# A change to a kernel

A Trainium2 kernel in raw Bass. Each change is traced through the code before it is run; then its result is given, and at the end why.

## The inputs

From the reference program:

~~~python
D_MODEL = 1024
BATCH = 1
SEQ = 256
DEPTH = 2
DEC_BATCH = 8
DEC_SEQ = 1
PAST_LEN = 2048
PAGE_SIZE = 128
N_LAYERS_A = (DEPTH + 1) // 2
N_LAYERS_B = DEPTH // 2
DN_HEADS = 8
DN_DK = 128
DN_DV = 128
DN_QK_W = DN_HEADS * DN_DK
DN_V_W = DN_HEADS * DN_DV
CONV_WIDTH = 4
CONV_CH = 2 * DN_QK_W + DN_V_W
CHUNK = 64
POOL_WINDOWS = (2, 4, 8, 16)
POOL_GROUPS = len(POOL_WINDOWS)
POOL_W = D_MODEL
POOL_GW = POOL_W // POOL_GROUPS
POOL_BUF = max(POOL_WINDOWS) - 1
N_MEM = 256
X_HEADS = 4
X_DH = 128
X_W = X_HEADS * X_DH
D_FF = 2816
N_EXPERTS = 8
TOP_K = 2
D_FF_EXPERT = 3584
A_IN_W = CONV_CH + DN_V_W + 2 * DN_HEADS + X_W
A_MIX_W = DN_V_W + X_W
B_IN_W = POOL_W + X_W
B_MIX_W = POOL_W + X_W
EPS = 1e-6
kernel_name = "hybrid_deltanet_pool_memxattn_decode_step"
_drawn_inputs = setup_inputs
def setup_inputs(seed: int = 0) -> dict:
    key = jax.random.key(seed)
    ks = iter(jax.random.split(key, 40))
    def nrm(shape, scale):
        return jax.random.normal(next(ks), shape, jnp.float32) * scale
    def gain(shape):
        return 1.0 + nrm(shape, 0.1)
    na, nb = N_LAYERS_A, N_LAYERS_B
    return {
        'x_prompt': nrm((BATCH, SEQ, D_MODEL), 1.0),
        'x_sample': nrm((DEC_BATCH, DEC_SEQ, D_MODEL), 1.0),
        'state_dn': nrm((na, DEC_BATCH, DN_HEADS, DN_DK, DN_DV), 0.1),
        'state_dn_conv': nrm((na, DEC_BATCH, CONV_WIDTH - 1, CONV_CH), 1.0),
        'state_pool': nrm((nb, DEC_BATCH, POOL_BUF, POOL_W), 1.0),
        'cache_mem_k': nrm((DEPTH, DEC_BATCH, N_MEM, X_HEADS, X_DH), 1.0),
        'cache_mem_v': nrm((DEPTH, DEC_BATCH, N_MEM, X_HEADS, X_DH), 1.0),
        'mem_prompt': nrm((BATCH, N_MEM, D_MODEL), 1.0),
        'a_norm1': gain((na, D_MODEL)),
        'a_w_in': nrm((na, D_MODEL, A_IN_W), D_MODEL ** -0.5),
        'a_conv_w': nrm((na, CONV_WIDTH, CONV_CH), CONV_WIDTH ** -0.5),
        'a_a_log': jnp.log(jax.random.uniform(next(ks), (na, DN_HEADS), jnp.float32, 1.0, 16.0)),
        'a_dt_bias': -4.0 + nrm((na, DN_HEADS), 0.5),
        'a_o_norm': gain((na, DN_DV)),
        'a_w_out': nrm((na, A_MIX_W, D_MODEL), A_MIX_W ** -0.5),
        'a_norm2': gain((na, D_MODEL)),
        'a_ffn_wi': nrm((na, D_MODEL, 2 * D_FF), D_MODEL ** -0.5),
        'a_ffn_wo': nrm((na, D_FF, D_MODEL), D_FF ** -0.5),
        'b_norm1': gain((nb, D_MODEL)),
        'b_w_in': nrm((nb, D_MODEL, B_IN_W), D_MODEL ** -0.5),
        'b_pool_w': nrm((nb, POOL_GROUPS, POOL_GW, POOL_GW), POOL_GW ** -0.5),
        'b_pool_scale': gain((nb, POOL_W)),
        'b_w_out': nrm((nb, B_MIX_W, D_MODEL), B_MIX_W ** -0.5),
        'b_norm2': gain((nb, D_MODEL)),
        'b_router': nrm((nb, D_MODEL, N_EXPERTS), D_MODEL ** -0.5),
        'b_moe_wi': nrm((nb, N_EXPERTS, D_MODEL, 2 * D_FF_EXPERT), D_MODEL ** -0.5),
        'b_moe_wo': nrm((nb, N_EXPERTS, D_FF_EXPERT, D_MODEL), D_FF_EXPERT ** -0.5),
        'm_norm': gain((DEPTH, D_MODEL)),
        'm_w_k': nrm((DEPTH, D_MODEL, X_W), D_MODEL ** -0.5),
        'm_w_v': nrm((DEPTH, D_MODEL, X_W), D_MODEL ** -0.5),
        'final_norm': gain((D_MODEL,)),
    }
def setup_inputs(seed=0):
    import zlib
    import numpy as np
    out = dict(_drawn_inputs(seed))
    spreads = {}
    factors = {}
    for name, (base, spread) in spreads.items():
        noise = np.random.default_rng([zlib.crc32(name.encode()), seed]).standard_normal(out[name].shape)
        drawn = base * np.exp(spread * noise) if base else spread * noise
        out[name] = __import__('jax').numpy.asarray(drawn.astype(out[name].dtype))
    for name, factor in factors.items():
        out[name] = (out[name] * factor).astype(out[name].dtype)
    return out
~~~

## The kernel

This version passes the check below. Parts that the changes do not touch are left out, as marked.

~~~python
from contextlib import ExitStack
import numpy as np
import concourse.bass as bass
from concourse import mybir
F32 = mybir.dt.float32
F32R = mybir.dt.float32r
I32 = mybir.dt.int32
ALU = mybir.AluOpType
ACT = mybir.ActivationFunctionType
AX = mybir.AxisListType.X
P = 128
D = 1024
KD = D // P
SEQ, NS = 256, 8
T = SEQ + NS
H = 8
NCH = SEQ // P
CW = 4
CT = 24
PRE = CW - 1 + SEQ + CW * NS
ACTW = PRE - (CW - 1)
S0 = SEQ + CW - 1
XH = 4
# ... lines 24 to 32 left out
SG, SL = 3, 32
C = SG * SL
# ... lines 35 to 41 left out
ARENA = DRAW * DCH + DSET * 2 * DCH
WREG = 28672
# ... lines 44 to 51 left out
assert RSTART % UCH == 0 and RSTART % XCH == 0
UP_SEM = [0, 1, 2, 3, 4, 5, 6, 14, 7, 8, 9, 10, 11, 12, 13, 15]
LOADS = [3] * RDOWN + [2] * (RUP - RDOWN)
# ... lines 55 to 60 stand in the diff
    SPREADS += [("y", lv, 0)] + [("turn", lv - 1, 1)] * (lv > 1) + [("turn", 0, 0), ("turn", 0, 1)] * (lv == 1)
    SPREADS += [("spread", lv, 0)] * (lv < LV - 1) + [("y", lv, 1)]
    SPREADS += [("turn", lv, 0), ("spread", lv, 1)] * (lv < LV - 1)
ON_ACT = {step: i + 1 for i, step in enumerate(SPREADS)}
ROWS_OUT = [("spread", 0, 0), ("masked", 0, 0), ("spread", 0, 1), ("masked", 0, 1)]
for lv in range(1, LV):
# ... lines 67 to 79 left out
AOUT_BANK = [1, 0, 2, 3, 4, 5, 6, 7]
OUT_BANK = [0, 1] + [6, 7] * 3
OUT_ORDER = [6, 7, 4, 5, 8, 9, 10, 11, 2, 3, 0, 1]
OUT_NEED = [2, 3, 4, 5, 6, 6, 6, 6, 7, 8, 9, 10]
DENSE = [(kind, i) for kind, n, _, _ in KINDS for i in range(n)]
ND = len(DENSE)
AT = {c: n for n, c in enumerate(DENSE)}
WIDTH = {kind: w for kind, _, w, _ in KINDS}
SPLIT = {kind: x for kind, _, _, x in KINDS}
HALVED = [n for n, (kind, _) in enumerate(DENSE) if SPLIT[kind]]
TURN = {n: q for q, n in enumerate(HALVED)}
# ... lines 91 to 100 left out
GON = 64
# ... lines 102 to 104 left out
GN = GDT + H
def build(nc, ins, outs):
    ctx = ExitStack()
    with ctx:
# ... lines 109 to 113 left out
        gains = sb("gains", GN)
# ... lines 115 to 123 left out
        sb("weights", WREG + 32)
        def at(name, off, n, dt):
            return nc.alloc_sbuf_tensor_at(name, [P, n], dt, offset=base + 4 * off)
        ring = at("ring", 0, WREG, F32)
# ... lines 128 to 130 left out
        PP = [ctx.enter_context(nc.psum_tensor(f"PP{i}", [P, 1024], F32)) for i in range(4)]
        def bank(b):
            return PP[b // 2][:, (b % 2) * 512:(b % 2) * 512 + 512]
# ... lines 134 to 143 left out
        def cut(buf, at, n):
            return buf[:, at:at + n]
        arena = ARENA
# ... lines 147 to 153 left out
        meml = [at(f"meml{i}", arena + 4096 * i + 2048, 2048, F32R) for i in range(2)]
        cath = [at("cath0", arena, 12 * T, F32R)]
        catl = [at("catl0", arena + 12 * T, 12 * T, F32R)]
        hidh = at("hidh", arena, FT * T, F32R)
        hidl = at("hidl", arena + FT * T, FT * T, F32R)
        uh = [None, at("uh1", arena + 2 * FT * T, KD * T, F32R)]
        ul = [None, at("ul1", arena + 2 * FT * T + KD * T, KD * T, F32R)]
# ... lines 161 to 167 stand in the diff
        T64b = cut(ring, arena + 5280, 1024)
        T64 = [cut(ring, arena + 5280 + 512 * c, 512).rearrange("p (x j) -> p x j", j=64) for c in range(2)]
        GEN = 1056 + 3168 + 4 * 1024 + 648 + 8100
# ... lines 171 to 174 left out
        gen = gat_("gen", 0, GEN)
# ... lines 176 to 183 left out
        cat = cut(gen, 1056, 12 * T).rearrange("p (m c) -> p m c", m=12)
# ... lines 185 to 187 left out
        SC = 8968
        SCN = GEN - SC
        memT = cut(gen, 1056, KD * NM).rearrange("p (k t) -> p k t", k=KD)
        sq = cut(gen, SC, KD * T)
        rt = cut(gen, SC + 2112, 264)
# ... lines 193 to 213 left out
        Ub = [cut(gen, SC + 1024, 1024), cut(ubuf, 0, 1024)]
        vtok = [cut(gen, SC + 2048, 1024), cut(ring, 2048, 1024)]
        ktail = [cut(gen, SC + 3072, 1024), cut(gen, 0, 1024)]
        wrow = [cut(gen, 4224, 1024), cut(ubuf, 1024, 1024)]
        Sb = cut(gen, SC + 5840, 1024)
# ... lines 219 to 225 stand in the diff
        kq = cut(gen, DS, 128).rearrange("p (n c) -> p n c", c=2)
        v64 = cut(gen, DS + 128, 64)
        kqd = cut(gen, DS + 192, 64)
        t64 = cut(gen, DS + 256, 64)
        u64 = cut(gen, DS + 320, 64)
        qku = cut(gen, DS + 384, 64)
        krow = cut(gen, DS + 448, 128)
        kqrow = cut(gen, DS + 704, 128)
        own16 = cut(gen, DS + 1728, 16)
# ... lines 235 to 241 stand in the diff
        poolbuf = cut(gen, SC + 5240, KD * NS * PW)
        pbuf = [cut(gen, o, 2 * PCOL).rearrange("p (m c) -> p m c", m=2) for o in (SC + 5240, 5280)]
        pd = [cut(gen, o, 2 * T).rearrange("p (m c) -> p m c", m=2) for o in (SC + 7552, 8320)]
        pst = cut(ring, arena, 8 * 135)
# ... lines 246 to 272 left out
        first, far = (cut(gen, 6380 + 24 * i, 24) for i in range(2))
# ... lines 274 to 290 left out
        cG, cnG, cdl, ceG, ctail, ceGl, lnb = (cut(small, 328 + 16 * i, 16) for i in range(7))
# ... lines 292 to 304 left out
        def s(name):
            if name not in names:
                names[name] = sem(name)
            return names[name]
# ... lines 309 to 320 left out
        def dense_high(a, n):
            x, q = arrived(a, n), TURN[n]
            if q >= DSET:
                name, count = read_by(HALVED[q - DSET])
                a.wait_ge(s(name), count)
            a.activation(halves(n)[0], x, ACT.Copy).then_inc(s("d_hi"), 1)
        def dense_low(v, n):
            v.wait_ge(s("d_hi"), TURN[n] + 1)
            high, low = halves(n)
            v.tensor_tensor(low, draw[n % DRAW][:, 0:WIDTH[DENSE[n][0]]], high.bitcast(F32), ALU.subtract)\
                .then_inc(s("d_lo"), 1)
        def up_of(c):
            return cut(ring, (RSTART + c % RUP * UCH) % WREG, UCH)
        def down_of(j):
            return cut(ring, (RSTART + j * XCH) % WREG, XCH)
        def cache_of(x):
            return cut(ring, ARENA + x * 2048, 2048)
        def state_part(k, g):
            r = k // 2
# ... lines 340 to 346 stand in the diff
            return b.rearrange("p (x j) -> p x j", j=32)
        def heads128(b):
            return b.rearrange("p (x j) -> p x j", j=P)
        @block.sync
        def _(sp):
# ... lines 352 to 354 left out
            sp.dma_start(gains[:, :], ins["gains"]).then_inc(s("memory_loaded"), 16)
# ... lines 356 to 464 left out
            sp.wait_ge(s("state_stored0"), 32)
# ... lines 466 to 469 left out
        def _(pool):
# ... lines 471 to 488 left out
            for i in range(NST + 1):
                pool.wait_ge(s("ain_mm"), 9 + i)
                pool.dma_start(step_rows[i].rearrange("p (j n) -> p j n", j=4), zrow[0:C].unsqueeze(1).to_broadcast([C, 4, 256]))\
# ... lines 492 to 499 stand in the diff
                    ins_.then_inc(s("faded_late"), 1)
            pool.wait_ge(s("dl_dt"), H)
            for b in (Ub[0], Ub[1], *Yw):
                pool.memset(b, 0.0).then_inc(s("diag_zero"), 1)
# ... lines 504 to 512 stand in the diff
                    ins_ = pool.tensor_copy(heads128(Ub[c])[quad(b), :, quad(b)], heads32(TU[c][:, 0:HALF])[quad(b)])
                ins_.then_inc(s("dl_ud"), 1)
            def cols64(m0):
                return act[:, m0:m0 + H, S0:S0 + CW * (NS - 1) + 1:CW].rearrange("p x b -> p b x")
            def sample_columns():
# ... lines 518 to 520 left out
                pool.tensor_copy(v64.rearrange("p (b x) -> p b x", x=H), cols64(16)).then_inc(s("sd_in"), 1)
            def sample_blocks():
                pool.wait_ge(s("sd_in"), 1)
                for c in range(2):
                    for g in range(4):
# ... lines 526 to 562 stand in the diff
            pool.memset(diag_b, 0.0).then_inc(s("diag_zero"), 1)
            pool.dma_start(poolbuf, ins["poolbuf"]).then_inc(s("poolbuf_loaded"), 16)
# ... lines 565 to 599 left out
        def _(a):
            own = [0]
            def link(ins_):
                own[0] += 1
                ins_.then_inc(s("act_own"), 1)
                a.wait_ge(s("act_own"), own[0])
# ... lines 606 to 712 left out
            def decays(c):
                a.wait_ge(s("dl_neg"), c + 1)
                for x in range(H):
                    a.activation(DT[c][:, x * P:(x + 1) * P], DT[c][:, x * P:(x + 1) * P], ACT.Exp,
                                 bias=cnG[:, c * H + x:c * H + x + 1]).then_inc(s("dl_dt"), 1)
            def diagonal(lv, c):
                a.wait_ge(s("dl_tu"), 2 * lv + c + 1)
                a.activation(heads128(Ub[c])[quad(2), :, quad(2)], heads32(TU[c][:, 0:HALF])[quad(2)], ACT.Copy).then_inc(s("dl_ev"), 1)
            def y_blocks(lv, c):
# ... lines 722 to 724 left out
                ins_.then_inc(s("dl_ev"), 1)
            def turned(lv, c):
                a.wait_ge(s("dl_tr"), 2 * lv + c + 1)
                a.activation(UC[c], bank(4 - 2 * c)[:, HALF:2 * HALF], ACT.Copy).then_inc(s("dl_ev"), 1)
            for t in range(36):
                if t == 33:
                    a.wait_ge(s("dl_tok"), 1)
                    a.activation(vtok[0], PP[1][:, :], ACT.Copy).then_inc(s("dl_vt"), 1)
                    a.wait_ge(s("coef_dif"), 1)
                    for dst, src in ((ceG, cG), (ctail, cdl), (ceGl, cgt[:, 0:16]), (sgb[:, 0:64], sgt[:, 0:64])):
                        a.activation(dst, src, ACT.Exp).then_inc(s("coef_exp"), 1)
                    decays(0)
                if t == 34:
# ... lines 738 to 747 stand in the diff
                a_evict(t)
                if t % 2:
                    next_high(AT["a_in", t // 2])
# ... lines 751 to 796 left out
            def half(b, g):
                return b[:, g * 512:(g + 1) * 512]
            def faded(k, parts=(0, 1)):
                for i in parts:
                    g = groups(k)[i]
                    for q in range(4):
                        n = 16 * (k // 2) + 4 * q + g
                        ins_ = a.activation(state[:, n * P:(n + 1) * P], state[:, n * P:(n + 1) * P], ACT.Copy, scale=sgb[:, n:n + 1])
                    ins_.then_inc(s("faded"), 1)
            y_blocks(3, 0)
            turned(2, 1)
            a.wait_ge(s("sd_mm"), 1)
            a.activation(kqrow, bank(6)[:, 0:P], ACT.Copy).then_inc(s("sd_row"), 1)
            a.wait_ge(s("sd_rows"), 1)
            a.activation(krow, bank(7)[:, P:2 * P], ACT.Copy).then_inc(s("sd_row"), 1)
# ... lines 812 to 818 stand in the diff
            y_blocks(4, 1)
            def key_quads(c):
                for b in (2, 3):
                    a.activation(heads128(Ub[c])[quad(b), :, quad(b)], heads32(TU[c][:, HALF:2 * HALF])[quad(b)], ACT.Copy)
            def first_half(c):
                a.wait_ge(s("dl_tu"), 2 * (LV - 1) + c + 1)
                for b in range(2):
                    a.activation(T64[c][quad(b), :, quad(b)], heads32(TU[c][:, 0:HALF])[quad(b)], ACT.Copy)
            def pair_rows(c):
                a.wait_ge(s("dl_y"), 2 * (LV - 1) + c + 1)
                a.activation(Y64[c], bank(5 - 2 * c)[:, 0:HALF], ACT.Copy).then_inc(s("dl_ev"), 1)
            def lower_pairs(c):
                a.wait_ge(s("dl_z"), 2 * LV + c + 1)
                a.activation(T64[c][quad(1), :, quad(0)], heads32(bank(4 - 2 * c)[quad(1), 0:HALF]), ACT.Copy, scale=-1.0)\
                    .then_inc(s("dl_ev"), 1)
            def half_rows(c):
                a.wait_ge(s("dl_y"), 2 * LV + c + 1)
                a.activation(Y128[c][64:128], bank(5 - 2 * c)[64:128, :], ACT.Copy).then_inc(s("dl_ev"), 1)
            pair_rows(0)
# ... lines 838 to 892 stand in the diff
            a.wait_ge(s("state_stored1"), 32)
            dense_high(a, AT["a_out", 1])
            def residual_norm(i, last, b):
                for t in range(KD):
                    tiles_ = last(t)
# ... lines 898 to 900 left out
                    a.activation(uh[i - 1][:, t * T:(t + 1) * T], h[:, t, :], ACT.Copy, scale=gains[:, b + t:b + t + 1])\
                        .then_inc(s("m_hi"), 1)
                    a.activation(sq[:, t * T:(t + 1) * T], h[:, t, :], ACT.Square).then_inc(s("norm_sq"), 1)
# ... lines 904 to 1001 left out
        def _(v):
            own = [0]
            def link(ins_):
                own[0] += 1
                ins_.then_inc(s("dve_own"), 1)
                v.wait_ge(s("dve_own"), own[0])
            m_lo = [0]
# ... lines 1009 to 1038 left out
            def memory_out(g):
# ... lines 1040 to 1043 left out
                else:
                    half, x = (i - 4) // 2, i % 2
# ... lines 1046 to 1202 left out
            def heads(b):
                return b.rearrange("p (m c) -> p m c", m=H)
# ... lines 1205 to 1226 left out
                v.tensor_tensor(PT[c], heads(PP[0][:, :]), heads(DT[c]), ALU.mult).then_inc(s("dl_pt"), 1)
# ... lines 1228 to 1237 left out
            def diagonal(lv, c):
                v.wait_ge(s("dl_tu"), 2 * lv + c + 1)
                v.tensor_copy(heads128(Ub[c])[quad(3), :, quad(3)], heads32(TU[c][:, 0:HALF])[quad(3)]).then_inc(s("dl_ym"), 1)
            def masked(c):
                if c:
                    v.wait_ge(s("ain_mm"), 36)
                v.tensor_tensor(steps[c].rearrange("p (l x j) -> p l x j", l=LV - 1, j=32),
                                heads32(bank(4 - 2 * c)[:, 0:HALF]).unsqueeze(1).to_broadcast([P, LV - 1, H, 32]),
                                step32.unsqueeze(2).to_broadcast([P, LV - 1, H, 32]), ALU.mult).then_inc(s("dl_ym"), 1)
# ... lines 1247 to 1261 left out
            def pair_blocks(c):
                v.wait_ge(s("dl_z"), 2 * LV + c + 1)
# ... lines 1264 to 1266 left out
                ins_.then_inc(s("dl_un"), 1)
            def half_blocks(c):
                v.wait_ge(s("dl_z"), 2 * LV + 2 + c + 1)
                v.tensor_scalar(heads128(Ub[c])[0:64, :, 64:128], bank(4 - 2 * c)[0:64, :].rearrange("p (x j) -> p x j", j=64),
                                -1.0, None, ALU.mult).then_inc(s("dl_un"), 1)
# ... lines 1272 to 1281 stand in the diff
                rk = bank(7)[:, 2 * P:3 * P].rearrange("p (g i c) -> p i g c", g=4, c=2)
                egs, bs = sgb[:, 0:64], sgb[:, 64:128]
                v.wait_ge(s("sd_rows"), 1)
                link(v.tensor_tensor(by_group(t64), rk[:, :, :, 0], by_group(egs), ALU.mult))
                link(v.tensor_tensor(u64, v64, t64, ALU.subtract))
# ... lines 1287 to 1291 left out
                v.tensor_tensor(cat[:, 0:H, SEQ:T].rearrange("p x b -> p b x"), as_bx(t64), as_bx(qku), ALU.add)\
                    .then_inc(s("sd_cat"), 1)
            v.wait_ge(s("conv_state"), 2)
            decay_mask(0)
            v.wait_ge(s("dl_tok"), 2)
            v.tensor_copy(vtok[1], PP[1][:, :]).then_inc(s("dl_vt"), 1)
# ... lines 1298 to 1328 left out
            diagonal(3, 1)
            y_blocks(4, 0)
            new_blocks(4, 0)
            y_blocks(4, 1)
# ... lines 1333 to 1351 stand in the diff
            def cat_low(k0, k1, cols):
                m_lo[0] += 1
                v.wait_ge(s("m_hi"), m_lo[0])
                lo, hi = (b.rearrange("p (k t) -> p k t", t=T) for b in (catl[0], cath[0]))
                v.tensor_tensor(lo[:, k0:k1, cols], cat[:, k0:k1, cols], hi[:, k0:k1, cols].bitcast(F32), ALU.subtract)\
                    .then_inc(s("m_lo"), 1)
# ... lines 1358 to 1389 stand in the diff
                for t in range(KD):
                    for n in range(chunks * t, chunks * (t + 1) - 1):
                        next_low(AT[CHUNKS[name], n])
                    v.wait_ge(s(f"{name}_mm"), chunks * (t + 1))
                    v.tensor_tensor(h[:, t, :], h[:, t, :], bank(banks[t])[:, 0:T], ALU.add).then_inc(s("h_new"), 1)
# ... lines 1395 to 1398 left out
            def scaled(i, t, g):
                m_lo[0] += 1
                v.wait_ge(s("m_hi"), m_lo[0])
                v.scalar_tensor_tensor(out=ul[i - 1][:, t * T:(t + 1) * T], in0=h[:, t, :], scalar=gains[:, g + t:g + t + 1],
                                       in1=uh[i - 1][:, t * T:(t + 1) * T].bitcast(F32), op0=ALU.mult, op1=ALU.subtract)\
                    .then_inc(s("m_lo"), 1)
# ... lines 1405 to 1413 left out
            def hidden_low(f):
                v.wait_ge(s("hid_hi"), f + 1)
                sl = slice(f * T, (f + 1) * T)
                v.tensor_tensor(hidl[:, sl], hidf[f % 2], hidh[:, sl].bitcast(F32), ALU.subtract).then_inc(s("hid_lo"), 1)
# ... lines 1418 to 1454 left out
            def pooled(n):
# ... lines 1456 to 1460 left out
                for j in range(g + 1):
                    sh, lo, dst = 1 << j, (2 << j) - 1, pbuf[j % 2]
# ... lines 1463 to 1645 left out
            def rows_out(st):
# ... lines 1647 to 1649 left out
                for h in range(2):
                    v.tensor_copy(yslot[0:2 * SL, 512 * h:512 * (h + 1)], z1[64 * h:64 * (h + 1), :])
                    v.wait_ge(s("y_part"), st * 2 + (h + 1))
                    half = yslot[2 * SL:C, 512 * h:512 * (h + 1)]
# ... lines 1654 to 1710 left out
        def _(t_):
# ... lines 1712 to 1719 left out
            def weights(n, nk):
                pe.wait_ge(s("d_lo"), TURN[n] + 1)
                return [x.rearrange("p (k c) -> p k c", k=nk) for x in halves(n)]
            def tile(out, w, col, moving, n, ks, first=True, last=True, ready=None):
                for i, (kw, km) in enumerate(ks):
                    if ready is not None:
                        pe.wait_ge(s("m_lo"), ready(i))
                    mm = split_product(out, [x[:, kw, col:col + P] for x in w],
                                       [x[:, km * n:(km + 1) * n] for x in moving],
                                       first and i == 0, last and i == len(ks) - 1)
                return mm
# ... lines 1731 to 1735 left out
            for g in range(16):
# ... lines 1737 to 1757 left out
                if i < 4:
                    mm = tile(bank(i)[:, 0:NM], w, (i % 2) * P, (memh[l], meml[l]), NM, square,
                              ready=first_ready if g == 0 else None)
# ... lines 1761 to 1906 left out
            def cols(c):
                return slice(c * P, (c + 1) * P)
            def head(x):
                return slice(x * P, (x + 1) * P)
# ... lines 1911 to 1919 left out
            def tokens(c, m0, out):
                for x in range(H):
                    mm = pe.transpose(out[:, head(x)], act[:, m0 + x, cols(c)], ident)
                mm.then_inc(s("dl_tok"), 1)
# ... lines 1924 to 1935 left out
                pe.wait_ge(s("dl_mt"), c + 1)
                blocks32(bank(4 - 2 * c)[:, 0:HALF], own, key_block(c)).then_inc(s("dl_z"), 1)
# ... lines 1938 to 1944 stand in the diff
                    pe.wait_ge(s("dl_ym"), ON_DVE["masked", 0, c])
                for x in range(H):
                    at_ = (lv - 1) * HALF + 32 * x
                    mm = pe.matmul(bank(5 - 2 * c)[quad(x % 4), x // 4 * P:x // 4 * P + P], steps[c][:, at_:at_ + 32], Ub[c][:, head(x)],
                                   start=True, stop=True)
                mm.then_inc(s("dl_y"), 1)
            def step_z(lv, c):
                pe.wait_ge(s("dl_ym"), ON_DVE["y", lv, c])
                pe.wait_ge(s("dl_ev"), max(ON_ACT["y", lv, c], ON_ACT["turn", lv - 1, c]))
# ... lines 1954 to 1965 left out
            def pair_y(c):
                pe.wait_ge(s("dl_tu"), 2 * (LV - 1) + c + 1)
                for x in range(H):
                    for b in (0, 2):
                        mm = pe.matmul(bank(5 - 2 * c)[quad(b + 1), quad(x)], MTb[c][quad(b), x * P + 32 * (b + 1):x * P + 32 * (b + 2)],
# ... lines 1971 to 1977 stand in the diff
                for x in range(H):
                    for b in (0, 2):
                        mm = pe.matmul(bank(4 - 2 * c)[quad(b), HALF + 32 * x:HALF + 32 * x + 32], Y64[c][quad(b + 1), quad(x)],
# ... lines 1981 to 1993 stand in the diff
                                   Ub[c][64:128, x * P + 64:(x + 1) * P], start=True, stop=True)
                mm.then_inc(s("dl_z"), 1)
            def outer(k):
                pe.wait_ge(s("sd_in"), k // 2 + 3)
                if k == 0:
                    pe.wait_ge(s("sd_cat"), 1)
                for i, g in enumerate(groups(k)):
                    if k:
                        pe.wait_ge(s("state_new"), 2 * k - 1 + i)
                    pe.matmul(bank(6 + i), krow[quad(g), :], ublk[k // 2][quad(g), :], start=True, stop=True).then_inc(s("sd_outer"), 1)
            pe.wait_ge(s("conv_silu"), 24)
            pe.wait_ge(s("l2_done"), 2 * H)
# ... lines 2006 to 2009 left out
            pe.wait_ge(s("dl_vt"), 1)
# ... lines 2011 to 2015 left out
            pe.wait_ge(s("dl_vt"), 2)
            gram(1, 8, PP[1])
            pe.wait_ge(s("dl_neg"), 2)
            pe.wait_ge(s("dl_dt"), 2 * H + 1)
# ... lines 2020 to 2039 left out
            pe.wait_ge(s("sd_in"), 2)
# ... lines 2041 to 2046 left out
            sample_sums(DBH // 2, DBH).then_inc(s("sd_mm"), 1)
# ... lines 2048 to 2055 left out
            pe.transpose(bank(7)[:, 2 * P:3 * P], kqrow, ident).then_inc(s("sd_mm"), 1)
# ... lines 2057 to 2060 left out
            step_z(4, 0)
            step_y(4, 1)
            pe.wait_ge(s("sd_u"), 1)
# ... lines 2064 to 2163 stand in the diff
                    .then_inc(s("norm_ss"), 1)
            base_f = base_a + 4
            for f in range(FT):
                w = [x.rearrange("p k (g c) -> p k g c", g=2) for x in weights(AT["wi", f], KD)]
# ... lines 2168 to 2171 left out
                for g in range(2):
                    if f == 0:
                        pe.wait_ge(s("h_new"), KD - 1 + g)
                    mm = tile(bank(2 * (f % 4) + g)[:, 0:T], [x[:, :, g, :] for x in w], 0, (uh[1], ul[1]), T, square,
                              ready=(lambda i: base_f + i + 1) if f == 0 and g == 0 else None)
# ... lines 2177 to 2192 left out
            def b_tile(t):
# ... lines 2194 to 2198 left out
                tile(bank(B_BANK[t])[:, 0:T], w, (t % 2) * P, (uh[2], ul[2]), T, square,
                     ready=(lambda i: base_b + i + 1) if t == 0 else None).then_inc(s("bin_mm"), 1)
# ... lines 2201 to 2265 left out
            for t in range(KD):
# ... lines 2267 to 2269 left out
                tile(bank(OUT_BANK[t])[:, 0:T], w, 0, (cath[1], catl[1]), T, [(k, k) for k in OUT_ORDER],
                     ready=(lambda i: base_o + OUT_NEED[i]) if t == 0 else None).then_inc(s("bout_mm"), 1)
# ... lines 2272 to 2363 left out
            for t in range(3):
                n = SL if t < 2 else NS
                for z, done, count in ((1, "xt_lo", 1), (0, "xt_hi", 2)):
                    if t == 0:
                        pe.wait_ge(s(done), count)
                    for x in range(2):
                        rows_ = slice(64 * x, 64 * x + 64)
# ... lines 2371 to 2375 left out
def kernel(**inputs):
# ... lines 2377 to 2398 left out
    J, I = i[:, None], i[None, :]
# ... lines 2400 to 2409 left out
    gains = np.concatenate([col(f["a_norm1"]), col(f["a_norm2"]), col(f["b_norm1"]), col(f["b_norm2"]),
# ... lines 2411 to 2428 left out
        "a_out": tiles(f["a_w_out"][0], P),
# ... lines 2430 to 2444 left out
    sent = {}
# ... lines 2446 to 2454 left out
    S = o["S"].reshape(P, H, P).transpose(1, 0, 2)[None, None]
# ... lines 2456 to 2463 left out
~~~

## The check

Each version is built for the chip and then run in the instruction-level simulator with its race detector on. The run must end, and the outputs must be finite and agree with the reference within bounds. A version can fail by a data race, a semaphore race, a deadlock, NaN or inf, wrong values, a read of memory that it has not written, or a refusal by the build. The simulator fills memory that was never written with NaN and refuses most reads of bytes that still belong to an earlier tile.

## Change 1, to the kernel above

~~~diff
--- before.py
+++ after.py
@@ -55,6 +55,9 @@
 GATHER_BANK = [4, 6, 7]
 EARLIER = [2, 2, 2, 2, 3, 3, 2] + [0] * 9
 LV = 5
+FADED_EARLY = [0, 1, 4, 6, 7]
+FADED_ACT = [2, 3, 5]
+PAIR_ROWS, LOWER_PAIRS, HALF_ROWS = (1, 3), (2, 5), (4, 6)
 HALF = H * 32
 SPREADS = [("spread", 0, 0), ("spread", 0, 1)]
 for lv in range(1, LV):
@@ -161,7 +164,7 @@
         assert 2 * FT * T + 2 * KD * T <= WREG - ARENA
         DT = [cut(ring, arena, 1024), cut(ring, 3072, 1024)]
         MTb = [cut(ring, arena + 1024, 1024), cut(ring, 0, 1024)]
-        kdec = cut(ring, 1024, 1024)
+        kd = cut(ring, 1024, 1024)
         UC = [cut(ring, arena + 3168 + 256 * c, 256) for c in range(2)]
         Y64 = [cut(ring, arena + 3680 + 256 * c, 256) for c in range(2)]
         Y128 = [cut(ring, arena + 4192 + 512 * c, 512) for c in range(2)]
@@ -219,7 +222,6 @@
         steps = [cut(ring, arena + 4192, 1024), Sb]
         Yw = [T64b, cut(ubuf, 1024, 1024)]
         qd = cut(gen, SC + 6864, 1024)
-        WT = cut(ring, 3072, 1024)
         PT = [DT[0].rearrange("p (x c) -> p x c", x=H), cat[:, 0:H, P:2 * P]]
         assert 6864 + 1024 <= SCN
         DS = SC + 4096
@@ -235,7 +237,7 @@
         kpad, upad = (cut(ring, arena + 6400 + 128 * i, 128) for i in range(2))
         assert 4096 + 1744 <= 5840 and 6400 + 256 <= CT * PRE
         urow = cut(gen, DS + 576, 128)
-        ublk = [cut(gen, DS + 704 + 512 * i, 512) for i in range(2)] + [cut(ring, arena + 2112 + 512 * i, 512) for i in range(2)]
+        ublk = [cut(gen, DS + 704 + 512 * i, 512) for i in range(2)] + [cut(ring, arena + CT * PRE + 2 * H * ACTW + 512 * i, 512) for i in range(2)]
         sil = [cut(gen, SC + 2640 + 264 * i, 264) for i in range(2)]
         hidf = [cut(gen, SC + 264 * i, 264) for i in range(2)]
         pin = cut(gen, SC, KD * PCOL).rearrange("p (m c) -> p m c", m=KD)
@@ -340,7 +342,6 @@
             return state[:, 16 * r * P:16 * (r + 1) * P].rearrange("p (q g c) -> p q g c", q=4, g=4)[:, :, g, :]
         def groups(k):
             return (2 * (k % 2), 2 * (k % 2) + 1)
-        FADES = 5
         def quad(b):
             return slice(32 * b, 32 * b + 32)
         def heads32(b):
@@ -492,8 +493,9 @@
                     .then_inc(s("rows_zeroed"), 16)
             pool.wait_ge(s("conv_state"), 2)
             store(outs["conv"], convio)
-            def faded(k):
-                for g in groups(k):
+            def faded(k, parts=(0, 1)):
+                for i in parts:
+                    g = groups(k)[i]
                     for q in range(4):
                         n = 16 * (k // 2) + 4 * q + g
                         ins_ = pool.tensor_scalar(state[:, n * P:(n + 1) * P], state[:, n * P:(n + 1) * P], sgb[:, n:n + 1], None, ALU.mult)
@@ -504,9 +506,6 @@
             pool.memset(kpad, 0.0)
             pool.memset(upad, 0.0).then_inc(s("diag_zero"), 1)
             pool.wait_ge(s("diag_zero"), 8)
-            pool.wait_ge(s("dl_dt"), 2 * H + 1)
-            pool.wait_ge(s("l2_done"), 2 * H)
-            pool.tensor_tensor(heads128(qd), act[:, 0:H, P:SEQ], heads128(qd), ALU.mult).then_inc(s("dl_ud"), 1)
             def diagonal(lv, c):
                 pool.wait_ge(s("dl_tu"), 2 * lv + c + 1)
                 for b in range(2):
@@ -526,37 +525,59 @@
                         pool.tensor_copy(kq_diag[:, 32 * g + c:32 * g + c + 130 * 15 + 1:130], kq[:, g:DBH:4, c])
                 pool.tensor_copy(kpad.rearrange("p (g c) -> p c g", g=4)[:, 0:16, :], kq[:, :, 0].rearrange("p (i g) -> p i g", g=4))
                 pool.tensor_tensor(kqd, kq[:, :, 0], kq[:, :, 1], ALU.mult).then_inc(s("sd_in"), 1)
-            pool.wait_ge(s("dl_ud"), 1)
             diagonal(0, 0)
             diagonal(0, 1)
-            pool.wait_ge(s("dl_ud"), 3)
+            pool.wait_ge(s("dl_ud"), 2)
             sample_columns()
             pool.wait_ge(s("sd_in"), 1)
             diagonal(1, 0)
-            pool.wait_ge(s("dl_ud"), 4)
+            pool.wait_ge(s("dl_ud"), 3)
             sample_blocks()
             pool.wait_ge(s("sd_in"), 2)
             diagonal(1, 1)
-            for lv in range(2, LV - 1):
-                for c in range(2):
-                    diagonal(lv, c)
+            pool.wait_ge(s("dl_ud"), 4)
+            pool.wait_ge(s("dl_dt"), 2 * H + 1)
+            pool.wait_ge(s("l2_done"), 2 * H)
+            pool.tensor_tensor(heads128(kd), act[:, H:2 * H, P:SEQ], heads128(qd), ALU.mult).then_inc(s("dl_ud"), 1)
+            pool.tensor_tensor(heads128(qd), act[:, 0:H, P:SEQ], heads128(qd), ALU.mult).then_inc(s("dl_ud"), 1)
+            pool.wait_ge(s("dl_ud"), 6)
+            diagonal(2, 0)
+            diagonal(2, 1)
+            diagonal(3, 0)
+            pool.wait_ge(s("dl_ud"), 9)
+            pool.wait_ge(s("sd_mm"), 1)
+            faded(0, (0,))
+            pool.wait_ge(s("faded_late"), 1)
+            diagonal(3, 1)
+            pool.wait_ge(s("dl_ud"), 10)
+            faded(0, (1,))
+            pool.wait_ge(s("faded_late"), 2)
             for c in range(2):
                 pool.wait_ge(s("dl_tu"), 2 * (LV - 1) + c + 1)
                 for b in range(2):
                     ins_ = pool.tensor_copy(heads128(Ub[c])[quad(b), :, quad(b)], heads32(TU[c][:, HALF:2 * HALF])[quad(b)])
                 ins_.then_inc(s("dl_ud"), 1)
-            pool.wait_ge(s("dl_ud"), 11)
+            pool.wait_ge(s("dl_ud"), 12)
             pool.wait_ge(s("sd_row"), 3)
             pool.wait_ge(s("sd_cat"), 1)
             for r in range(4):
                 pool.tensor_tensor(ublk[r].rearrange("p (n c) -> p n c", c=P), urow.unsqueeze(1).to_broadcast([P, 4, P]),
                                    own16[:, 4 * r:4 * r + 4].unsqueeze(2).to_broadcast([P, 4, P]), ALU.mult).then_inc(s("sd_in"), 1)
-            pool.wait_ge(s("sd_in"), 6)
-            for k in range(FADES, 8):
-                faded(k)
-            for i in range(4):
+            def sent(i):
                 pool.wait_ge(s("state_new"), 4 * (i + 1))
                 pool.dma_start(outs["state"][i], state[:, i * DCH:(i + 1) * DCH]).then_inc(s(f"state_stored{i // 2}"), 16)
+            faded(1)
+            faded(4)
+            sent(0)
+            faded(6)
+            sent(1)
+            faded(7)
+            pool.wait_ge(s("m_hi"), 3 * KD + 2)
+            lo, hi = (b.rearrange("p (k t) -> p k t", t=T) for b in (catl[0], cath[0]))
+            pool.tensor_tensor(lo[:, H:H + XH, :], cat[:, H:H + XH, :], hi[:, H:H + XH, :].bitcast(F32), ALU.subtract).then_inc(s("m_lo"), 1)
+            sent(2)
+            dense_low(pool, AT["a_out", 0])
+            sent(3)
             pool.wait_ge(s("S_done"), 2)
             pool.dma_start(outs["S"], Sb).then_inc(s("kv_S_stored"), 16)
             pool.wait_ge(s("kv_S_stored"), 80)
@@ -738,10 +759,6 @@
                     decays(1)
                     a.activation(qd, PP[0][:, :], ACT.Exp).then_inc(s("dl_dt"), 1)
                 if t == 35:
-                    a.wait_ge(s("dl_tok"), 3)
-                    for x in range(H):
-                        ins_ = a.activation(kdec[:, x * P:(x + 1) * P], PP[0][:, x * P:(x + 1) * P], ACT.Copy, scale=ceG[:, H + x:H + x + 1])
-                    ins_.then_inc(s("dl_vt"), 1)
                     a.wait_ge(s("diag_zero"), 8)
                     diagonal(0, 0)
                     diagonal(0, 1)
@@ -812,7 +829,6 @@
             diagonal(3, 0)
             y_blocks(3, 1)
             turned(3, 0)
-            faded(0, (0,))
             diagonal(3, 1)
             y_blocks(4, 0)
             turned(3, 1)
@@ -838,55 +854,47 @@
             first_half(0)
             a.wait_ge(s("sd_rows"), 2)
             a.activation(urow, bank(6)[:, P:2 * P], ACT.Copy).then_inc(s("sd_row"), 1)
+            lower_pairs(0)
             pair_rows(1)
-            lower_pairs(0)
             first_half(1)
-            lower_pairs(1)
-            faded(0, (1,))
             key_quads(0)
             half_rows(0)
+            lower_pairs(1)
             key_quads(1)
             half_rows(1)
-            faded(1)
             def solved(c):
                 for g in range(2):
                     a.wait_ge(s("dl_uu"), 2 * c + g + 1)
                     a.activation(half(wrow[c], g), bank(4 - 2 * c + g), ACT.Copy).then_inc(s("dl_u"), 1)
             cat_h = cath[0].rearrange("p (k t) -> p k t", t=T)
             parts = (slice(0, P), slice(P, T))
+            sqv = sq.rearrange("p (k t) -> p k t", t=T)
             def squares(c):
-                sqv = sq.rearrange("p (k t) -> p k t", t=T)
-                a.activation(sqv[:, :, parts[c]], cat[:, 0:H, parts[c]], ACT.Square).then_inc(s("on_sq"), 1)
+                a.wait_ge(s("dl_o"), c + 1)
+                a.activation(sqv[:, :, c * P:(c + 1) * P], heads128(PP[2 * c][:, :]), ACT.Square).then_inc(s("on_sq"), 1)
             def head_root(c):
                 a.wait_ge(s("on_mm"), 2 * c + 1)
-                a.activation(rt[:, parts[c]], bank(0)[:, 0:parts[c].stop - parts[c].start], ACT.Sqrt,
+                a.activation(rt[:, parts[c]], bank(4 - c)[:, 0:parts[c].stop - parts[c].start], ACT.Sqrt,
                              bias=epsc[:, 0:1], scale=1.0 / P).then_inc(s("head_rt"), 1)
+            faded(2)
             solved(0)
-            faded(2)
-            a.wait_ge(s("dl_tok"), 5)
-            for g in range(2):
-                a.activation(half(WT, g), bank(g), ACT.Copy, scale=-1.0).then_inc(s("dl_u"), 1)
             faded(3)
             a.wait_ge(s("dl_o"), 1)
-            a.activation(cat[:, 0:H, parts[0]], PP[0][:, :].rearrange("p (m c) -> p m c", m=H), ACT.Copy).then_inc(s("dl_cat"), 1)
-            a.wait_ge(s("dl_cat"), 1)
+            a.wait_ge(s("sd_cat"), 1)
+            a.activation(sqv[:, :, SEQ:T], cat[:, 0:H, SEQ:T], ACT.Square).then_inc(s("on_sq"), 1)
             squares(0)
+            faded(5, (0,))
+            head_root(0)
             solved(1)
-            head_root(0)
-            faded(4)
-            a.wait_ge(s("dl_o"), 2)
-            a.activation(cat[:, 0:H, SEQ - P:SEQ], PP[2][:, :].rearrange("p (m c) -> p m c", m=H), ACT.Copy).then_inc(s("dl_cat"), 1)
-            a.wait_ge(s("dl_cat"), NCH)
-            a.wait_ge(s("sd_cat"), 1)
-            squares(1)
+            faded(5, (1,))
             a.wait_ge(s("att_cat"), 2)
-            a.wait_ge(s("sd_outer"), 16)
             a.activation(cat_h[:, H:H + XH, :], cat[:, H:H + XH, :], ACT.Copy).then_inc(s("m_hi"), 1)
+            a.wait_ge(s("state_stored0"), 32)
+            dense_high(a, AT["a_out", 0])
             a.wait_ge(s("on_done"), 1)
             a.activation(cat_h[:, 0:H, parts[0]], cat[:, 0:H, parts[0]], ACT.Copy).then_inc(s("m_hi"), 1)
+            squares(1)
             head_root(1)
-            a.wait_ge(s("state_stored0"), 32)
-            dense_high(a, AT["a_out", 0])
             for i in range(2):
                 a.wait_ge(s("on_done"), 2 + i)
                 a.activation(cat_h[:, 4 * i:4 * i + 4, parts[1]], cat[:, 4 * i:4 * i + 4, parts[1]], ACT.Copy).then_inc(s("m_hi"), 1)
@@ -1272,10 +1280,10 @@
             def state_sum(k):
                 for i, g in enumerate(groups(k)):
                     v.wait_ge(s("sd_outer"), 2 * k + i + 1)
-                    if k < FADES:
-                        v.wait_ge(s("faded"), 2 * k + i + 1)
+                    if k in FADED_ACT:
+                        v.wait_ge(s("faded"), 2 * FADED_ACT.index(k) + i + 1)
                     else:
-                        v.wait_ge(s("faded_late"), 2 * (k - FADES) + i + 1)
+                        v.wait_ge(s("faded_late"), 2 * FADED_EARLY.index(k) + i + 1)
                     v.tensor_tensor(state_part(k, g), state_part(k, g), heads128(bank(6 + i)), ALU.add).then_inc(s("state_new"), 1)
             def sample_rows():
                 v.wait_ge(s("sd_mm"), 2)
@@ -1333,19 +1341,25 @@
             new_blocks(4, 1)
             triangle(0)
             pair_blocks(0)
+            state_sum(0)
             pair_blocks(1)
-            state_sum(0)
             key_rows(0)
             half_blocks(0)
+            state_sum(1)
             triangle(1)
             half_blocks(1)
-            state_sum(1)
             state_sum(2)
             parts = (slice(0, P), slice(P, T))
             def gated(c):
-                v.wait_ge(s("on_sq"), c + 1)
-                link(v.scalar_tensor_tensor(out=cat[:, 0:H, parts[c]], in0=z[:, :, parts[c]], scalar=gains[:, GON:GON + 1],
-                                            in1=cat[:, 0:H, parts[c]], op0=ALU.mult, op1=ALU.mult))
+                v.wait_ge(s("on_sq"), c + 2)
+                cols = slice(c * P, (c + 1) * P)
+                v.scalar_tensor_tensor(out=cat[:, 0:H, cols], in0=z[:, :, cols], scalar=gains[:, GON:GON + 1],
+                                       in1=heads(PP[2 * c][:, :]), op0=ALU.mult, op1=ALU.mult).then_inc(s("dl_cat"), 1)
+            def sample_gated():
+                v.wait_ge(s("on_sq"), 1)
+                cols = slice(SEQ, T)
+                v.scalar_tensor_tensor(out=cat[:, 0:H, cols], in0=z[:, :, cols], scalar=gains[:, GON:GON + 1],
+                                       in1=cat[:, 0:H, cols], op0=ALU.mult, op1=ALU.mult)
             def head_inverse(c):
                 v.wait_ge(s("head_rt"), c + 2)
                 v.reciprocal(rs[:, parts[c]], rt[:, parts[c]]).then_inc(s("head_inv"), 1)
@@ -1358,32 +1372,38 @@
             v.wait_ge(s("dl_ds"), 1)
             v.tensor_copy(Sb, PP[2][:, :]).then_inc(s("S_done"), 1)
             state_sum(3)
+            v.wait_ge(s("dl_tok"), 5)
+            v.tensor_tensor(vtok[1], vtok[1], PP[1][:, :], ALU.subtract).then_inc(s("dl_vt"), 1)
+            state_sum(4)
+            sample_gated()
             gated(0)
-            state_sum(4)
             head_inverse(0)
+            state_sum(5)
             v.wait_ge(s("on_mm"), 2)
+            v.wait_ge(s("dl_cat"), 1)
             v.tensor_tensor(cat[:, 0:H, parts[0]], cat[:, 0:H, parts[0]], heads(PP[0][:, :]), ALU.mult).then_inc(s("on_done"), 1)
-            state_sum(5)
             state_sum(6)
             gated(1)
+            head_inverse(1)
             state_sum(7)
-            cat_low(H, H + XH, slice(0, T))
-            head_inverse(1)
+            m_lo[0] += 1
+            v.wait_ge(s("m_lo"), m_lo[0])
             cat_low(0, H, parts[0])
             v.wait_ge(s("on_mm"), 4)
+            v.wait_ge(s("dl_cat"), 2)
             tail_ = T - P
             for i in range(2):
                 ev = cat[:, 0:H, parts[1]].rearrange("p (r j) t -> p j r t", j=4)[:, 2 * i:2 * i + 2]
-                rows_ = PP[2 + i][:, :].rearrange("p (j f) -> p j f", j=2)[:, :, 0:2 * tail_].rearrange("p j (r t) -> p j r t", r=2)
+                rows_ = PP[1 + i][:, :].rearrange("p (j f) -> p j f", j=2)[:, :, 0:2 * tail_].rearrange("p j (r t) -> p j r t", r=2)
                 ins_ = v.tensor_tensor(ev, ev, rows_, ALU.mult)
             ins_.then_inc(s("on_done"), 2)
-            dense_low(v, AT["a_out", 0])
             for i in range(2):
                 cat_low(4 * i, 4 * i + 4, parts[1])
             v.wait_ge(s("dl_ds"), NCH)
             v.wait_ge(s("dl_o"), NCH)
             link(v.tensor_tensor(heads(Sb), heads(Sb), per_head(1, ceGl), ALU.mult))
-            v.tensor_tensor(Sb, Sb, PP[1][:, :], ALU.add).then_inc(s("S_done"), 1)
+            v.tensor_tensor(Sb, Sb, PP[3][:, :], ALU.add).then_inc(s("S_done"), 1)
+            v.wait_ge(s("d_lo"), TURN[AT["a_out", 0]] + 1)
             dense_low(v, AT["a_out", 1])
             v.wait_ge(s("kv_S_stored"), 80)
             def residual(name, chunks, banks, i, g):
@@ -1938,7 +1958,7 @@
             def spread_in(lv, c):
                 pe.wait_ge(s("dl_ev"), ON_ACT["spread", lv, c])
                 pe.wait_ge(s("dl_ym"), ON_DVE["spread", lv, c])
-                pe.wait_ge(s("dl_ud"), 1 + 2 * lv + c + 1)
+                pe.wait_ge(s("dl_ud"), 2 * lv + c + 1 + 2 * (lv > 1))
             def step_y(lv, c):
                 spread_in(lv - 1, c)
                 if lv == 1:
@@ -1971,7 +1991,7 @@
                                        TU[c][quad(b), quad(x)], start=True, stop=True)
                 mm.then_inc(s("dl_y"), 1)
             def pair_z(c):
-                pe.wait_ge(s("dl_ev"), len(ON_ACT) + c + 1)
+                pe.wait_ge(s("dl_ev"), len(ON_ACT) + PAIR_ROWS[c])
                 upper = block_of(TU[c], HALF)
                 for x in range(H):
                     pe.matmul(bank(4 - 2 * c)[quad(1), quad(x)], upper(x, 1), Y64[c][quad(1), quad(x)], start=True, stop=True)
@@ -1981,13 +2001,13 @@
                                        upper(x, b + 1), start=True, stop=True)
                 mm.then_inc(s("dl_z"), 1)
             def half_y(c):
-                pe.wait_ge(s("dl_ev"), len(ON_ACT) + 2 + c + 1)
+                pe.wait_ge(s("dl_ev"), len(ON_ACT) + LOWER_PAIRS[c])
                 for x in range(H):
                     mm = pe.matmul(bank(5 - 2 * c)[64:128, 64 * x:64 * x + 64], MTb[c][0:64, x * P + 64:(x + 1) * P], T64[c][0:64, x, :],
                                    start=True, stop=True)
                 mm.then_inc(s("dl_y"), 1)
             def half_z(c):
-                pe.wait_ge(s("dl_ev"), len(ON_ACT) + 4 + c + 1)
+                pe.wait_ge(s("dl_ev"), len(ON_ACT) + HALF_ROWS[c])
                 pe.wait_ge(s("dl_un"), c + 1)
                 for x in range(H):
                     mm = pe.matmul(bank(4 - 2 * c)[0:64, 64 * x:64 * x + 64], Y128[c][64:128, 64 * x:64 * x + 64],
@@ -2064,100 +2084,96 @@
             pe.transpose(bank(6)[:, P:2 * P], upad, ident).then_inc(s("sd_rows"), 1)
             pair_y(0)
             step_z(4, 1)
-            pe.wait_ge(s("dl_vt"), 3)
             pe.wait_ge(s("dl_kt"), 1)
             gram(0, 0, PP[0])
+            pair_z(0)
             pair_y(1)
-            pair_z(0)
             outer(0)
+            half_y(0)
             pair_z(1)
-            half_y(0)
             pe.wait_ge(s("dl_pt"), 1)
             tokens(0, 8, PP[0])
+            half_z(0)
             half_y(1)
-            half_z(0)
             outer(1)
             pe.wait_ge(s("dl_kt"), 2)
             gram(1, 0, PP[0])
             def head_sums(c, out, at_, n):
-                pe.wait_ge(s("on_sq"), c + 1)
+                pe.wait_ge(s("on_sq"), c + 2)
                 for x in range(H):
                     j, r = x % 4, x // 4
                     mm = pe.matmul(out[32 * j:32 * j + 32, 0:n], pick[:, 31 - r:63 - r], sq[:, x * T + at_:x * T + at_ + n],
                                    start=(r == 0), stop=(r == H // 4 - 1))
                 mm.then_inc(s("on_mm"), 1)
             pe.wait_ge(s("dl_un"), 3)
-            pe.wait_ge(s("dl_ud"), 10)
+            pe.wait_ge(s("dl_ud"), 12)
             for x in range(H):
                 mm = pe.matmul(PP[2][:, head(x)], Ub[0][:, head(x)], vtok[0][:, head(x)], start=True, stop=True)
                 if x % 4 == 3:
                     mm.then_inc(s("dl_uu"), 1)
             half_z(1)
             outer(2)
-            pe.wait_ge(s("dl_un"), 4)
-            pe.wait_ge(s("dl_ud"), 11)
-            pe.wait_ge(s("dl_pt"), 2)
-            for x in range(H):
-                mm = pe.matmul(PP[0][:, head(x)], kdec[:, head(x)], Ub[1][:, head(x)], start=True, stop=True)
-            mm.then_inc(s("dl_tok"), 1)
             for x in range(H):
                 pe.wait_ge(s("dl_u"), x // 4 + 1)
                 mm = pe.matmul(PP[2][:, head(x)], ktail[0][:, head(x)], wrow[0][:, head(x)], start=True, stop=True)
             mm.then_inc(s("dl_ds"), 1)
-            pe.wait_ge(s("dl_u"), 4)
+            pe.wait_ge(s("dl_pt"), 2)
             for x in range(H):
                 mm = pe.matmul(PP[0][:, head(x)], wrow[0][:, head(x)], PT[0][:, x, :], start=True, stop=True)
             mm.then_inc(s("dl_o"), 1)
+            outer(3)
             pe.wait_ge(s("S_done"), 1)
+            pe.wait_ge(s("dl_un"), 4)
             for x in range(H):
-                pe.matmul(PP[1][:, head(x)], Ub[1][:, head(x)], vtok[1][:, head(x)], start=True, stop=False)
-                mm = pe.matmul(PP[1][:, head(x)], WT[:, head(x)], Sb[:, head(x)], start=False, stop=True)
+                mm = pe.matmul(PP[1][:, head(x)], kd[:, head(x)], Sb[:, head(x)], start=True, stop=True)
+            mm.then_inc(s("dl_tok"), 1)
+            outer(4)
+            head_sums(0, bank(4), 0, P)
+            pe.wait_ge(s("dl_vt"), 3)
+            for x in range(H):
+                mm = pe.matmul(PP[1][:, head(x)], Ub[1][:, head(x)], vtok[1][:, head(x)], start=True, stop=True)
                 if x % 4 == 3:
                     mm.then_inc(s("dl_uu"), 1)
-            outer(3)
-            head_sums(0, bank(0), 0, P)
-            for x in range(H):
-                pe.wait_ge(s("dl_u"), 4 + x // 4 + 1)
-                pe.matmul(PP[2][:, head(x)], Sb[:, head(x)], qd[:, head(x)], start=True, stop=False)
-                mm = pe.matmul(PP[2][:, head(x)], wrow[1][:, head(x)], PT[1][:, x, :], start=False, stop=True)
-            mm.then_inc(s("dl_o"), 1)
-            outer(4)
+            outer(5)
             pe.wait_ge(s("dl_cat"), 1)
             pe.wait_ge(s("head_inv"), 2)
             for x in range(H):
                 col = 32 * (x % 4) + x // 4
                 mm = pe.matmul(PP[0][:, head(x)], ident[:, col:col + 1].to_broadcast([P, P]), rs[:, 0:P], start=True, stop=True)
             mm.then_inc(s("on_mm"), 1)
-            outer(5)
             for x in range(H):
-                mm = pe.matmul(PP[1][:, head(x)], ktail[1][:, head(x)], wrow[1][:, head(x)], start=True, stop=True)
-            mm.then_inc(s("dl_ds"), 1)
+                pe.wait_ge(s("dl_u"), 2 + x // 4 + 1)
+                pe.matmul(PP[2][:, head(x)], Sb[:, head(x)], qd[:, head(x)], start=True, stop=False)
+                mm = pe.matmul(PP[2][:, head(x)], wrow[1][:, head(x)], PT[1][:, x, :], start=False, stop=True)
+            mm.then_inc(s("dl_o"), 1)
             outer(6)
+            head_sums(1, bank(3), P, T - P)
             outer(7)
+            order = [(k, k) for k in (*range(H, H + XH), *range(H))]
+            base_a = 3 * KD + 1
+            need = [1] * XH + [3] * 4 + [4] * 4
+            def a_out_tile(t, k0, k1, ready=None):
+                return tile(bank(AOUT_BANK[t])[:, 0:T], weights(AT["a_out", t], 12), 0, (cath[0], catl[0]), T, order[k0:k1],
+                            first=k0 == 0, last=k1 == len(order), ready=ready)
             pe.wait_ge(s("on_done"), 1)
-            head_sums(1, bank(0), P, T - P)
+            a_out_tile(0, 0, XH, lambda i: base_a + 1)
             pe.wait_ge(s("head_inv"), 3)
             pe.wait_ge(s("dl_cat"), 2)
-            pe.wait_ge(s("state_new"), 16)
             for x in range(H):
                 at_, r = 32 * (x % 4), x // 4
-                mm = pe.matmul(bank(4 + x % 4)[:, r * (T - P):(r + 1) * (T - P)],
+                mm = pe.matmul(bank(2 + x % 4)[:, r * (T - P):(r + 1) * (T - P)],
                                ident[at_:at_ + 32, at_ + r:at_ + r + 1].to_broadcast([32, P]),
                                rs[at_:at_ + 32, P:T], start=True, stop=True)
             mm.then_inc(s("on_mm"), 1)
-            order = [(k, k) for k in (*range(H, H + XH), *range(H))]
-            base_a = 3 * KD + 1
-            need = [1] * XH + [3] * 4 + [4] * 4
-            for t in range(KD):
-                w = weights(AT["a_out", t], 12)
-                if t == 0:
-                    pe.wait_ge(s("on_done"), 1)
-                if t == 1:
-                    pe.wait_ge(s("head_rt"), 3)
-                if t == 2:
+            pe.wait_ge(s("state_new"), 16)
+            for x in range(H):
+                mm = pe.matmul(PP[3][:, head(x)], ktail[1][:, head(x)], wrow[1][:, head(x)], start=True, stop=True)
+            mm.then_inc(s("dl_ds"), 1)
+            a_out_tile(0, XH, len(order), lambda i: base_a + need[XH + i]).then_inc(s("aout_mm"), 1)
+            for t in range(1, KD):
+                if t == 6:
                     pe.wait_ge(s("S_done"), 2)
-                tile(bank(AOUT_BANK[t])[:, 0:T], w, 0, (cath[0], catl[0]), T, order,
-                     ready=(lambda i: base_a + need[i]) if t == 0 else None).then_inc(s("aout_mm"), 1)
+                a_out_tile(t, 0, len(order)).then_inc(s("aout_mm"), 1)
             def sum_squares(i):
                 pe.wait_ge(s("norm_u"), NU + 1 + (FT + 1) * (i - 2))
                 pe.matmul(bank(SUM_BANK[i])[:, 0:T], ones[:, :], sq[:, (KD - 1) * T:KD * T], start=True, stop=True)\
~~~

### Trace

1. Hunks in order.
- Constants: `FADED_EARLY`, `FADED_ACT`, `PAIR_ROWS`, `LOWER_PAIRS`, `HALF_ROWS`.
- `kdec` becomes `kd` at ring 1024; `WT` (ring 3072) goes; `ublk[2:4]` move from arena+2112 to arena+`CT*PRE+2*H*ACTW`.
- Pool: split fades, later `qd`, new `kd`, renumbered `dl_ud`, interleaved `sent(i)`, one `m_lo` and one `d_lo` increment.
- ACT: `kdec` and `WT` copies removed, `dl_ev` order changed, squares read PSUM, `dense_high` earlier.
- DVE: state sums moved, `vtok[1]` minus PP[1], `gated` from PSUM, `sample_gated`, on-norm rows in PP[1..2], final state from PP[3].
- PE: new thresholds and order, head sums in banks 4 and 3, a_out tile 0 split.

2. `dl_ud` count. Pool increments: diagonals (0,0),(0,1),(1,0),(1,1) give 1 to 4; `kd` 5, `qd` 6; (2,0),(2,1),(3,0) give 7 to 9; (3,1) 10; key quads 11, 12. `2*lv+c+1+2*(lv>1)` gives 1, 4, 7 for (0,0),(1,1),(2,0), and 10 for (3,1). All match. The PE wait for 12 before the first U product covers `kd`, `qd` and both key quads.

3. `dl_ev` after `len(ON_ACT)`. ACT order is pair_rows(0)=1, lower_pairs(0)=2, pair_rows(1)=3, half_rows(0)=4, lower_pairs(1)=5, half_rows(1)=6; `first_half` and `key_quads` do not increment. This equals (1,3),(2,5),(4,6). first_half(1) precedes lower_pairs(1), and key_quads(c) precedes half_rows(c). PE runs pair_z(0), pair_y(1), outer(0), half_y(0), pair_z(1). ACT waits on `dl_z` 11, `dl_y` 10, `dl_y` 11 and `dl_z` 12 in that order, so there is no cycle.

4. Fades and sums. `faded_late`: k=0 gives 1,2; 1 gives 3,4; 4 gives 5,6; 6 gives 7,8; 7 gives 9,10. `state_sum(6)` waits 2*3+1=7 and 8. ACT: k=2,3,5 give 1..6. Is state faded before the samples are read? Pool waits `sd_mm` 1, which `sample_sums(...)` sets at its end. Could that wait stall PE? sample_sums needs `sd_in` 2, incremented before it on Pool; diagonal(3,1) is wanted only by the later step_y(4,1). No cycle.

5. Interleaved stores. sent(0) wants `state_new` 4, i.e. sums 0 and 1, whose fades are already issued. sent(1) wants 8: sums 2 and 3 use ACT fades. faded(6) precedes sent(1), and faded(7) precedes the `m_hi` wait. sent(2) wants 12: sum 5 uses faded(5), whose second part follows solved(1). solved(1) needs `dl_uu` 3,4, hence `dl_vt` 3, set by DVE before state_sum(4). outer(5) needs 9 and 10. Closed.

6. Recurrence. The old value was Ub1ᵀ·v − (kdecᵀ·Ub1)ᵀ·S, that is Ub1ᵀ(v − kdec·S). The new one forms kdᵀ·S, subtracts it from `vtok[1]`, then multiplies by Ub1. `kd` is keys times `qd`, the exponential of PP[0]. The matmul filling PP[0] is left out, so equality with `ceG` per token is not printed; `qd` already scales the queries that meet the same carried state, which is consistent.
The `kd` instruction reads `qd`, and the next reads the same view of `qd` and overwrites it in place. PE reads both after `dl_ud` 12.

7. Is ring 1024..2047 free when Pool writes `kd`? Pool has passed `dl_tu` 4, from level 1 of chunk 1, which descends from masked(1) and its `ain_mm` 36 wait. `kd` is last read by the product that sets `dl_tok` 5, as `kdec` was; `vtok[1]` by `dl_uu` 4, as before. Reload waits in sync are left out, but those counts still mark the last readers.

8. `ublk[2:4]`: 24*291=6984, plus 16*288=4608, is 11592; the end is 12616, inside the 15840 that the assert guarantees. If act follows the pre-activation block this is its value channels (m≥16); the placement is left out. Their readers are value tokens and `v64`, finished before `sd_cat`, which Pool awaits. The old place, arena+2112..3136, lay under cath[0] heads H on, which explains the dropped `sd_outer` 16 wait. It closes.

9. PSUM, PP[0]. The `dl_vt` 3 wait before gram(0,0) guarded `kdec`; the remaining reader is covered by `dl_kt` 1. squares(0) reads PP[0] and sets `on_sq` 2; gated(0) waits 2, so ACT and DVE do not collide. PE rewrites PP[0] after `dl_cat` 1. A_out tile 0 opens bank 1 after `on_done` 1, and no other group starts there before it ends.

10. PSUM, others. head_sums(0) takes bank 4 after `S_done` 1; head_root(0) reads it, and PE rewrites PP[2] after `head_inv` 2. PP[1]: the kd product waits `dl_un` 4, U waits `dl_vt` 3, and head_sums(1) in bank 3 follows `dl_u` 4. The broadcast rows go to banks 2..5 after `head_inv` 3 and `dl_cat` 2; 2*136=272 columns fit, and DVE's PP[1+i] matches. PP[3] is reused after `state_new` 16, and tiles 6, 7 wait `S_done` 2. Tiles 2..5 follow tile 0, whose last `m_lo` follows DVE's reads.

11. PT[1] lies in cat columns P..2P. Does gated(1) overwrite it early? It waits `on_sq` 3, set by squares(1) after `dl_o` 2, the matmul that reads PT[1]. The sample columns: ACT's square sets `on_sq` 1 after `sd_cat`; sample_gated waits it; the later in-place product waits `dl_cat` 2, a later completion on the same queue, and the Trainium skill calls VectorE's queue strict FIFO. gated(c) has a single PSUM tensor input, within that skill's PSUM page rule.

12. SBUF overlays. sq covers SC..SC+2112, over Ub[0] and 64 columns of `vtok[0]`; it is written after `dl_o` 1, hence after the U product. Catl heads H on are arena+5280..6336, over T64; half_y(1) is done before `dl_o` 1, which ACT awaits before `m_hi`.

13. Two incrementing engines on `m_lo`. Pool takes 3*KD+2 after `m_hi` 3*KD+2; DVE waits that value before its next increment. Earlier values were consumed by PE. PE needs base_a+1, then 3 and 4, which cat_low supplies. `d_lo`: Pool increments for a_out 0, and DVE waits `TURN+1` before a_out 1. Both are ordered. Pool touches only SBUF here.

14. Tail liveness. dense_high(a_out 0) waits `state_stored0` 32, from sent(0) and sent(1), needing sums up to 3. It precedes squares(1) and head_root(1), but nothing up to sum 3 needs those. PE reaches a_out tile 0 after outer(7), which needs sum 6. gated(1) and head_inverse(1) get `on_sq` 3 and, through head_sums(1), `head_rt` 3. state_sum(7) then allows PP[3], `dl_ds` 2 and sent(3). No cycle.

15. Weighing. The riskiest accesses are the early cath write, closed by the moved ublk, and the shared `m_lo`, closed by `v.wait_ge(s("m_lo"), m_lo[0])`. Residual risk sits in left-out sync waits and the act placement. No fault follows from the printed lines, so a pass is forecast.

Verdict before the run: it passes the check (chance of passing: 84 in 100).

### Result

The version passed the check. It also gave the right result on a Trainium2 chip.

## Why change 1 passed

A near version failed with a data race:

~~~text
RaceCondition: Single-core race (core 0)
READ(gen_64) without proper synchronization with prior op WRITE(gen_64) which is Activation instruction #303, but this READ is only synchronized with Activation instructions through #302.
Prior Instruction I-2363 : ACT Activation wait:S[dl_o]>=1 out=[dt.float32@gen_64_set+8968:[[17068, 128], [264, 8], [1, 128]]] in=[dt.float32@PP0_set:[[1024, 128], [1, 1024]], 0, 1, 0] func=ActivationFunctionType.Square  update:S[on_sq]++1
[cut]
~~~

From that version to this one:

~~~diff
--- before.py
+++ after.py
@@ -2100,5 +2100,5 @@
             gram(1, 0, PP[0])
             def head_sums(c, out, at_, n):
-                pe.wait_ge(s("on_sq"), c + 1)
+                pe.wait_ge(s("on_sq"), c + 2)
                 for x in range(H):
                     j, r = x % 4, x // 4
~~~

The change adds a third `on_sq` increment ahead of the other two. ACT first squares the sample columns, `sqv[:, :, SEQ:T]`, giving 1; `squares(0)` gives 2 and `squares(1)` gives 3. Each reader must therefore be shifted by one. `head_sums` holds `pe.wait_ge(s("on_sq"), c + 2)`, so `head_sums(0, bank(4), 0, P)` waits for 2 and `head_sums(1, bank(3), P, T - P)` for 3. `gated(c)` is shifted too.

The near version differs only in `c + 1`. There `head_sums(0, ...)` passes on the sample squares alone, while it reads `sq` columns 0 to 127 of each head, which `squares(0)` writes. The message names that writer: Activation Square from `PP0_set`, waiting `dl_o` >= 1, output at `gen_64_set+8968` (SC) as 8 rows of 128 at step 264, `update:S[on_sq]++1`. The read was synchronized only through #302, one Activation instruction earlier, and the write was #303.

The message does not print the reader; likely it is the first `pick` matmul of `head_sums`. The rule comes from the code's counts and the message: the threshold of the wait that orders a read must reach the increment of the instruction that wrote the bytes, or one ordered behind that write. Before the change `c + 1` was right, because `squares(0)` itself gave 1.

The trace in hindsight. The forecast was right. The deciding wait was not tested: steps 9 and 11 count `on_sq` as 1, 2, 3 and apply it to `gated`, but step 10 closes `head_sums` only on the bank, "takes bank 4 after `S_done` 1", and never quotes its `c + 2` wait for the data in `sq`. Step 14 mentions `head_sums(1)` only for liveness. So the place where the near version broke was left open. Steps 6, 7 and 8 rested on left-out lines (the matmul behind `qd`, the reload waits, the placement of `act`), as did step 9 on `dl_kt` 1. The pass settles these for the simulator, and the right result on the chip supports the rewritten `kd` algebra.

To carry over. When a change puts a new increment ahead of existing ones on a shared semaphore, recount the threshold of every waiter on it, and match each to the instruction that wrote the bytes that waiter reads, not only to its PSUM bank.
